# A change to a kernel

A Trainium2 kernel in Tile. Each change is traced through the code before it is run; then its result is given, and at the end why.

## The inputs

From the reference program:

~~~python
D_MODEL = 1024
BATCH = 1
SEQ = 2048
DEPTH = 1
DEC_BATCH = 8
DEC_SEQ = 16
PAST_LEN = 1024
CHUNK = 64
Q_BLOCK = 128
D_MIX = D_MODEL
SB_WIDTH = D_MIX // 2
SB_HEAD_DIM = 64
SB_HEADS = SB_WIDTH // SB_HEAD_DIM
HG_WIDTH = D_MIX - SB_WIDTH
HG_HEAD_DIM = 128
HG_HEADS = HG_WIDTH // HG_HEAD_DIM
SPLIT_WIDTHS = [SB_WIDTH] * 4 + [HG_WIDTH] * 4
D_IN = sum(SPLIT_WIDTHS)
DEEPNORM_ALPHA = (2 * DEPTH) ** 0.25
DEEPNORM_BETA = (8 * DEPTH) ** -0.25
LN_EPS = 1e-5
RMS_EPS = 1e-6
kernel_name = "stickbreak_hgrn2_deepnorm_stream_step"
_first_inputs = setup_inputs
_narrow_inputs = setup_inputs
~~~

The reference program's inputs, by name, type and shape:

~~~text
x_prompt: float32 [1, 2048, 1024]
x_sample: float32 [8, 16, 1024]
cache_k: float32 [1, 8, 8, 1024, 64]
cache_v: float32 [1, 8, 8, 1024, 64]
state_s: float32 [1, 8, 4, 128, 128]
w_in: float32 [1, 1024, 4096]
w_out: float32 [1, 1024, 1024]
lb_logits: float32 [2, 512]
hgrn_norm_g: float32 [1, 512]
ln_g: float32 [1, 1024]
ln_b: float32 [1, 1024]
~~~

## The kernel

This version passes the check below. Parts that the changes do not touch are left out, as marked.

~~~python
from contextlib import ExitStack
import numpy as np
import concourse.bass as bass
import concourse.tile as tile
from concourse import mybir
from concourse._compat import with_exitstack
F32 = mybir.dt.float32
F32R = mybir.dt.float32r
U8 = mybir.dt.uint8
AF = mybir.ActivationFunctionType
ALU = mybir.AluOpType
PSUM = bass.MemoryType.PSUM
DRAM = bass.MemoryType.DRAM
P = 128
DM = 1024
KT = DM // P
T = 2048
NB, TS = 8, 16
PAST = 1024
H, DH = 8, 64
HG, DG = 4, 128
ALPHA = 2.0 ** 0.25
LN_EPS = 1e-5
RMS_EPS = 1e-6
LEVELS = (1, 2, 4, 8, 16, 32, 64)
BLK = 32
EB = 2
PRE = 2
NL = LEVELS.index(BLK)
TW = 384
TX = T + P
CW = 512
PASSES = ((0, 4), (4, 6), (6, 8))
HRATE = 1.0
SRATE = 0.95
CRATE = 2
ORATE = 0.9
QA, KA, VA, GA, QH, FH, IH, GH = (512 * i for i in range(8))
def constants():
    i = np.arange(P)
    s, t = i[:, None], i[None, :]
    x = s ^ t
    lev = np.stack([(s < t) & (x >= m) & (x < 2 * m) for m in LEVELS[:NL]] + [s == t], 1)
# ... lines 44 to 53 left out
def stream_step_kernel(ctx: ExitStack, tc: tile.TileContext, x_prompt, x_sample, cache_k, cache_v, state_s,
# ... lines 55 to 59 left out
    mm, act, dve, pool, dma = nc.tensor.matmul, nc.scalar, nc.vector, nc.gpsimd, nc.sync
    ALLOC = lambda name, bufs=1, **k: tc.tile_pool(name=name, bufs=bufs, **({} if "space" in k and k["space"] == DRAM
                                                                             else {"reuse_waits": "tile"}), **k)
    f32 = lambda ap: ap.bitcast(F32)
    cst = ctx.enter_context(ALLOC("cst"))
    scr = ctx.enter_context(ALLOC("scr", space=DRAM))
    ident = cst.tile([P, P], F32, name="ident")
    dma.dma_start(ident, ident_d)
    ones = cst.tile([P, P], F32R, name="ones")
    pool.memset(f32(ones), 1.0)
    lev = cst.tile([P, NL + 1, P], U8, name="lev")
    hmask = cst.tile([P, H], F32, name="hmask")
    qT_d = scr.tile([4, 2, P, TX], F32, name="qT_d")
    kT_d = scr.tile([4, 2, P, TX], F32, name="kT_d")
    gT_d = scr.tile([4, P, TX], F32, name="gT_d")
    ks_d = scr.tile([P, 512], F32, name="ks_d")
    vs_d = scr.tile([P, 512], F32, name="vs_d")
    v_d = scr.tile([TX, H, P], F32, name="v_d")
    mx_d = [scr.tile([P, TX], F32, name=f"mx_d{e}") for e in range(KT)]
    nhalf = cst.tile([P, 4], F32, name="nhalf")
    pool.memset(nhalf, -0.5)
    vecs = cst.tile([P, 12], F32, name="vecs")
    lb = cst.tile([P, HG], F32, name="lb")
    oml = cst.tile([P, HG], F32, name="oml")
    ng = vecs[:, 8:12]
    def copy(eng, dst, src):
        if eng is act:
            act.copy(dst, src)
        elif eng is pool:
            pool.tensor_scalar(dst, src, 1.0, None, ALU.mult)
        else:
            eng.tensor_copy(dst, src)
    def split(eng_hi, eng_lo, hi, lo, src):
        copy(eng_hi, hi, src)
        eng_lo.tensor_tensor(lo, src, f32(hi), ALU.subtract)
    late = []
    def defer(fn, n=2):
        late.append([n, fn])
    def tick():
        for d in late:
            d[0] -= 1
        while late and late[0][0] <= 0:
            late.pop(0)[1]()
    def rsqrt(dst, src, scale, eps):
        pool.tensor_scalar(dst, src, scale, eps, ALU.mult, ALU.add)
        pool.tensor_tensor(dst, dst, nhalf[:, :dst.shape[1]], ALU.pow)
    def bc(ap, n):
        return ap.unsqueeze(2).to_broadcast([ap.shape[0], ap.shape[1], n])
    LZ = 3
    LS = 2
    SB = 2 * LZ + 2
    PB = 4
    GO = 1
# ... lines 113 to 115 left out
    for job, (h, g0, g1) in enumerate(jobs):
        first[job] = len(units)
        for G in range(g0, g1):
            first.setdefault((h, G // 2), len(units))
            nk = (2 * G + 2) * P
            for lo in range((nk - 1) // CW * CW, -1, -CW):
                units.append((job, G, lo, min(lo + CW, nk), lo + CW >= nk, lo == 0))
    NU = len(units)
    NS = 90
    HOLD = 1
    MG = 1
    SH0 = pool
    SH1 = dve
    KE = pool
    WE = dve
    SE = dve
    Ks, Vs, Qs, Gs, Os, U = {}, {}, {}, {}, {}, {}
    todo = {}
    later, later2, later3 = [], [], []
    def at(step, fn):
        todo.setdefault(max(step, -LZ - 9), []).append(fn)
    def load_k(job, i):
        h, g0, g1 = jobs[job]
        c = (g1 - 1) // 4 - i
        if c < 0:
            return
        if i == 0:
            Ks[job] = (wn if job == 0 else stk).tile([P, T], F32R, name="kst", tag="kst" if job else "wh")
        p, o = h // 2, (h % 2) * DH
        cs = slice(c * 1024, min((c + 1) * 1024, g1 * 256))
        for r in range(2):
            dma.dma_start(f32(Ks[job])[r * DH:(r + 1) * DH, cs], kT_d[p][r, o:o + DH, cs])
    def load_v(job, i):
        h, g0, g1 = jobs[job]
        c = (g1 - 1) // 4 - i
        if c < 0:
            return
        if i == 0:
            Vs[job] = stk.tile([P, 16, P], F32R, name="vst", tag="vst")
        b0, b1 = c * 8, min((c + 1) * 8, g1 * 2)
        dma.dma_start(f32(Vs[job])[:, b0:b1], v_d[b0 * P:b1 * P, h, :].rearrange("(b p) c -> p b c", p=P))
    def load_q(h, g):
        p, o = h // 2, (h % 2) * DH
        if h == g == 0:
            Qs["pre"] = wn.tile([P, 2, 2, 512], F32R, name="qr", tag="wl")
        q = Qs["pre"][:, g] if h == 0 and g < 2 else qk.tile([P, 2, 512], F32R, name="qr", tag="qr")
        cs = slice(g * 512, (g + 1) * 512)
        for r in range(2):
            dma.dma_start(f32(q)[r * DH:(r + 1) * DH], qT_d[p][:, o:o + DH, cs].rearrange("a d t -> d a t"))
        Qs[(h, g)] = q
    hg_ctx, wn_ctx = ExitStack(), ExitStack()
    wn = wn_ctx.enter_context(ALLOC("wn", side="right"))
    with ExitStack() as ph:
        E = lambda *a, **k: ph.enter_context(ALLOC(*a, **k))
        R = lambda *a, **k: hg_ctx.enter_context(ALLOC(*a, side="right", **k))
# ... lines 171 to 175 left out
        xr = E("xr", 2)
        ev = E("ev", 2)
        st = [[stp.tile([P, P], F32, name=f"st{h}_{j}") for j in range(3)] for h in range(HG)]
# ... lines 179 to 183 left out
        TILES = {0: [(0, 384), (384, 384), (768, 384)], 1: [(0, 384), (384, 384), (768, 256)]}
        def tok0(half, t):
            return T if half == 0 and t >= 1024 else half * 1024 + t
        def spans(half, t0, n):
            if half == 0 and t0 + n > 1024:
                return [(0, t0, 1024 - t0), (1024 - t0, T, t0 + n - 1024)]
            return [(0, half * 1024 + t0, n)]
        A = [(KA, 0), (QA, 0), (VA, 0), (GA, 0), (VA, 2), (KA, 1), (QA, 1), (GA, 1),
# ... lines 192 to 208 left out
        def load_raw(upto):
            while nload[0] < len(loads) and nload[0] < upto:
                i, c = loads[nload[0]]
                half, sec, j = order[i]
                c0 = sec + j * P
                if wide(sec):
                    r = wp.tile([P, 4, 2 * P], F32, name="wr", tag="wr")
                    dma.dma_start(r, w_in[0][c * 512:(c + 1) * 512, c0:c0 + 2 * P].rearrange("(k p) c -> p k c", p=P))
                else:
                    r = wp.tile([P, KT, P], F32, name="wr", tag="wr")
                    dma.dma_start(r, w_in[0][:, c0:c0 + P].rearrange("(k p) c -> p k c", p=P))
                raws[(i, c)] = r
                nload[0] += 1
# ... lines 222 to 225 left out
        def split_w(i):
# ... lines 227 to 230 left out
            hi = (wn if w else wp).tile([P, KT, m * P], F32R, name="wh", tag="wh", bufs=1 if w else 2)
            lo = (wn if w else wp).tile([P, KT, m * P], F32R, name="wl", tag="wl", bufs=1 if w else 2)
# ... lines 233 to 242 left out
        def load_x(half, b):
            if b >= (9 if half == 0 else 8) or (half, b) in xraw:
                return
            r = xr.tile([P, DM], F32, name=f"x{half}_{b}", tag="x")
            t = tok0(half, b * P)
            dma.dma_start(r, x_s if t == T else x_prompt[0, t:t + P, :])
            xraw[(half, b)] = r
        def prep_x(half, i):
            t0, n = TILES[half][i]
            xh = xt.tile([P, KT, TW], F32R, name="xh", tag=f"xh{i}")
            xl = xt.tile([P, KT, TW], F32R, name="xl", tag=f"xl{i}")
            xT[i] = xh, xl
            for b in range(t0 // P, (t0 + n) // P):
                load_x(half, b)
                load_x(half, b + 1)
                r = xraw[(half, b)]
                for k4 in range(2):
                    ps = pt.tile([P, 4, P], F32, name="xT", tag="pt")
                    for k in range(4):
                        c = (k4 * 4 + k) * P
                        nc.tensor.transpose(ps[:, k], r[:, c:c + P], ident)
                    o = b * P - t0
                    dst = lambda z: z[:, k4 * 4:k4 * 4 + 4, o:o + P]
                    split(act, dve, dst(xh), dst(xl), ps)
                    yield
        def pe_T(i, o, n, w):
            (wh, wl), (xh, xl) = w, xT[i]
            for k in range(KT):
                mm(o, wh[:, k], xh[:, k, :n], start=k == 0, stop=False)
                mm(o, wh[:, k], xl[:, k, :n], start=False, stop=False)
                mm(o, wl[:, k], xh[:, k, :n], start=False, stop=k == KT - 1)
                if k in (2, 5):
                    yield
        def pe_N(i, o, b, w):
            (wh, wl), (xh, xl) = w, xT[i]
            ts = slice(b * P, (b + 1) * P)
            for k in range(KT):
                mm(o, xh[:, k, ts], wh[:, k], start=k == 0, stop=False)
                mm(o, xh[:, k, ts], wl[:, k], start=False, stop=False)
                mm(o, xl[:, k, ts], wh[:, k], start=False, stop=k == KT - 1)
                if k == 3:
                    yield
        def silu_to(dst, o, n, scalar=None):
            sg = ev.tile([P, TW], F32, name="sg", tag="sg", bufs=1)
            act.activation(sg[:, :n], o, AF.Sigmoid)
            if scalar is None:
                dve.tensor_tensor(dst, o, sg[:, :n], ALU.mult)
            else:
                dve.scalar_tensor_tensor(dst, o, scalar, sg[:, :n], ALU.mult, ALU.mult)
        def evac_T(half, sec, j, i, o, n, hg):
# ... lines 293 to 301 left out
            else:
                e = ev.tile([P, TW], F32, name="ev", tag="ev")
# ... lines 304 to 306 left out
                else:
                    e2 = ev.tile([P, 2, TW], F32R, name="e2", tag="e2", bufs=EB)
# ... lines 309 to 319 left out
        def k_natural(half, j, t0, n, e):
            nb = n // P
            ps = pt.tile([P, 4, P], F32, name="kn", tag="pt")
            for b in range(nb):
                nc.tensor.transpose(ps[:, b], e[:, b * P:(b + 1) * P], ident)
            kn = ev.tile([P, 3, P], F32, name="kn", tag="kn")
            act.copy(kn[:, :nb], ps[:, :nb])
            defer(lambda: k_store(half, j, t0, n, kn))
        def k_store(half, j, t0, n, kn):
            for a, c, m in spans(half, t0, n):
                b0, bn = a // P, m // P
                if c == T:
                    dma.dma_start(ks_d[:, j * P:(j + 1) * P], kn[:, b0])
                    continue
                for hh in range(2):
                    dma.dma_start(k_prompt[0, 0, 2 * j + hh, c:c + m].rearrange("(b p) d -> p b d", p=P),
                                  kn[:, b0:b0 + bn, hh * DH:(hh + 1) * DH])
        def evac_N(half, sec, j, i, b, o, hg):
# ... lines 338 to 342 left out
            vt = ev.tile([P, 256], F32, name="vt", tag="kn")
            vs = ev.tile([P, 4, 2, DH], F32R, name="vs", tag="e2", bufs=EB)
# ... lines 345 to 349 left out
        def v_store(j, r0, vt, vs):
            if r0 < T:
                dma.dma_start(v_d[r0:r0 + P, 2 * j:2 * j + 4], f32(vs).rearrange("t h a d -> t h (a d)"))
            v3 = vt.rearrange("t (h d) -> t h d", d=DH)
            if r0 == T:
                dma.dma_start(vs_d[:, j * P:j * P + 256], vt)
            if r0 < T:
                dma.dma_start(v_prompt[0, 0, 2 * j:2 * j + 4, r0:r0 + P].rearrange("h t d -> t h d"), v3)
        def hgrn(half, h, hg, t0, nch):
# ... lines 359 to 365 left out
            if smp:
                s0 = xr.tile([P, NB, P], F32, name="s0", tag="x")
                dma.dma_start(s0, state_s[0, :, h].rearrange("b d e -> d b e"))
            kS = hw.tile([P, TW], F32, name="kS", tag="kS")[:, :n]
            dve.tensor_scalar(kS, f, -1.0, 1.0, ALU.mult, ALU.add)
            sc = hw.tile([P, 3, P], F32, name="sc", tag="sc")
            dp = hw.tile([P, TW], F32, name="dp", tag="kN")[:, :n]
            dh = hw.tile([P, TW], F32R, name="dh", tag="dh")[:, :n]
            dl = hw.tile([P, TW], F32R, name="dl", tag="dl")[:, :n]
# ... lines 375 to 378 left out
            def scores(k):
                ps = psc.tile([P, 4, P], F32, name="ps", tag="ps")
                for c in range(k):
                    mm(ps[:, c], ch(kS, c), ch(q, c), start=True, stop=True)
                return ps[:, :k]
            tot = f
            tot16 = None
            for li, m in enumerate(LEVELS):
                k = nch if m < TS else npr
                if m < BLK:
                    ps = scores(k)
                    dve.copy_predicated(sc[:, :k], lev[:, li:li + 1].to_broadcast([P, k, P]), ps)
                else:
                    ps = psc.tile([P, 4, P], F32, name="ps", tag="ps")
                    for s0_ in range(0, P, 2 * m):
                        for c in range(k):
                            mm(ps[s0_:s0_ + m, c, :m], kS[:, c * P + s0_:c * P + s0_ + m],
                               q[:, c * P + s0_ + m:c * P + s0_ + 2 * m], start=True, stop=True)
                    for s0_ in range(0, P, 2 * m):
                        dve.tensor_copy(sc[s0_:s0_ + m, :k, s0_ + m:s0_ + 2 * m], ps[s0_:s0_ + m, :k, :m])
                nn = k * P
                q4 = q[:, :nn].rearrange("p (b two m) -> p b two m", two=2, m=m)
# ... lines 401 to 404 left out
                nt = hw.tile([P, TW // 2 // m], F32, name=f"tot{m}", tag=f"tot{m}")[:, :nn // (2 * m)]
# ... lines 406 to 409 left out
                if m == 2:
                    copy(act, dh, dp)
                if m == 4:
                    pool.tensor_tensor(dl, dp, f32(dh), ALU.subtract)
                yield
            ps = psc.tile([P, 4, P], F32, name="ps", tag="ps")[:, :nch]
# ... lines 416 to 418 left out
            pk = pt.tile([P, 4, P], F32, name="pk", tag="pt")
            for c in range(nch):
                nc.tensor.transpose(pk[:, c], ch(kS, c), ident)
            kN = hw.tile([P, 3, P], F32, name="kN", tag="kN")
            act.copy(kN[:, :nch], pk[:, :nch])
            if smp:
                qz = xr.tile([P, NB, P], F32, name="qz", tag="x")
# ... lines 426 to 429 left out
            po = pho.tile([P, 4, P], F32, name="po", tag="po")
            pu = pt.tile([P, 4, P], F32, name="pu", tag="pt")
# ... lines 432 to 434 left out
            tmp = hw.tile([P, 2, P], F32, name="stt", tag="stt")
# ... lines 436 to 455 left out
            ms = hw.tile([P, 4], F32, name="ms", tag="ms")
            mo = hw.tile([P, 3, P], F32, name="mo", tag="mo")
# ... lines 458 to 460 left out
            rs = hw.tile([P, 4], F32, name="rs", tag="rs")
            rsqrt(rs[:, :nch], ms[:, :nch], 1.0 / DG, RMS_EPS)
            yield
            on = hw.tile([P, 3, P], F32, name="on", tag="on", bufs=1)
            dve.tensor_tensor(on[:, :nch], po[:, :nch], bc(rs[:, :nch], P), ALU.mult)
            yield
            pq = pt.tile([P, 4, P], F32, name="pq", tag="pt")
# ... lines 468 to 475 left out
            if smp:
# ... lines 477 to 480 left out
                for b in range(NB):
                    if b % 4 == 0:
                        pb = psc.tile([P, 4, P], F32, name="pb", tag="ps")
# ... lines 484 to 487 left out
        def small():
            levf = xr.tile([P, NB, P], F32, name="levf", tag="x")[:, :NL + 1]
            dma.dma_start(levf, levels_d)
            dma.dma_start(hmask, hmask_d)
            vraw = xr.tile([12, P], F32, name="vraw", tag="x")
            dma.dma_start(vraw[0:8, :], lb_logits.rearrange("r (h p) -> (r h) p", p=P))
            dma.dma_start(vraw[8:12, :], hgrn_norm_g[0].rearrange("(h p) -> h p", p=P))
            pool.tensor_copy(lev, levf)
            pv = pt.tile([P, 512], F32, name="pv", tag="pt")
            nc.tensor.transpose(pv[:, :12], vraw, ident[:12, :12])
            dve.tensor_copy(vecs, pv[:, :12])
            mx = cst.tile([P, HG], F32, name="lbmx")
            ee = cst.tile([P, 2, HG], F32, name="lbe")
            den = cst.tile([P, HG], F32, name="lbd")
            dve.tensor_tensor(mx, vecs[:, 0:4], vecs[:, 4:8], ALU.max)
            for r in range(2):
                dve.tensor_tensor(ee[:, r], vecs[:, 4 * r:4 * r + 4], mx, ALU.subtract)
            act.activation(ee, ee, AF.Exp)
            dve.tensor_tensor(den, ee[:, 0], ee[:, 1], ALU.add)
            dve.reciprocal(den, den)
            dve.tensor_tensor(lb, ee[:, 0], den, ALU.mult)
            dve.tensor_scalar(oml, lb, -1.0, 1.0, ALU.mult, ALU.add)
        chains = []
        credit = [0.0]
        def step_chain():
            if not chains:
                return False
            g = chains.pop(0)
            done = next(g[1], 0) == 0
            if not done:
                chains.insert(min(1, len(chains)), g)
            return True
        RATE = HRATE
        prep = []
        def run_prep(n):
            while prep and n:
                if next(prep[0], 0) == 0:
                    prep.pop(0)
                else:
                    n -= 1
        def weave(rate):
            tick()
            run_prep(1)
            credit[0] = min(credit[0] + rate, 2.0)
            while credit[0] >= 1.0 and step_chain():
                credit[0] -= 1.0
        def drain(upto):
            while any(c[0] <= upto for c in chains):
                step_chain()
                tick()
        def gen1(g):
            for _ in g:
                yield 1
        load_x(0, 0)
        load_raw(2)
        load_x(0, 1)
# ... lines 544 to 550 left out
        for i, (half, sec, j) in enumerate(order):
            hg = None
            if sec == IH:
                drain(4 * half + j - 2)
                for c in range(2):
                    ihs[j + c] = hp.tile([P, 9, P], F32, name="hi", tag="hi", bufs=3)
                hg = [ihs[j], ihs[j + 1]]
            elif sec in (FH, QH, GH):
                if sec == FH:
                    drain(4 * half + j - 2)
                    hgs[j] = {a: hp.tile([P, 3 * TW], F32, name=f"h{a}", tag=f"h{a}") for a in "qfg"}
# ... lines 562 to 573 left out
            for ti, (t0, n) in enumerate(TILES[half]):
                if wide(sec):
                    for b in range(n // P):
                        ps = pp.tile([P, 512], F32, name="pj", tag="pj")
                        o = ps[:, :256]
                        for _ in pe_N(ti, o, b, w):
                            weave(RATE)
                        evac_N(half, sec, j, ti, b, o, hg)
                        weave(RATE)
                else:
                    ps = pp.tile([P, 512], F32, name="pj", tag="pj")
                    o = ps[:, :n]
                    for _ in pe_T(ti, o, n, w):
                        weave(RATE)
                    for a in pend:
                        k_natural(*a)
                    pend = []
                    kn = evac_T(half, sec, j, ti, o, n, hg)
                    if kn:
                        pend.append(kn)
                    weave(RATE)
                if ti == (i == 0):
                    split_w(i + 1)
                elif ti == 1 and i + 2 < len(order):
                    load_raw(first_load[i + 2] + 2)
                if last:
                    prep.append(gen1(prep_x(1, ti)))
            if i == 0:
                small()
            if sec == GH:
                for t0, n in TILES[half]:
                    chains.append((4 * half + j, gen1(hgrn(half, j, hg, t0, n // P))))
        for a in pend:
            k_natural(*a)
        for _ in range(4):
            tick()
    with ExitStack() as ph:
        E = lambda *a, **k: ph.enter_context(ALLOC(*a, **k))
        stk = E("stk", 2)
        qk = E("qk", 2)
        row = E("row", 2)
        fix = E("fix")
        wtp = E("wtp", 4)
        pz = E("pz", 2, space=PSUM)
        smp_ctx = ExitStack()
        skr = smp_ctx.enter_context(ALLOC("skr"))
        tri16 = fix.tile([P, TS], F32, name="tri16")
        dma.dma_start(tri16, tri16_d)
        identr = fix.tile([P, P], F32R, name="identr")
        ntri = fix.tile([P, P], F32R, name="ntri")
        copy(pool, identr, ident)
        NK = 4
        keeps = [fix.tile([P, CW + 1], F32, name=f"keep{i}") for i in range(NK)]
        for t in keeps:
            pool.memset(t[:, CW:CW + 1], 1.0)
        dma.dma_start(keeps[0][:, :P], ntri_d)
        copy(pool, ntri, keeps[0][:, :P])
        SC = DH ** -0.5
        cnt = [0]
        def new_keep(ks):
            cnt[0] += 1
            return ks[cnt[0] % len(ks)]
        def scan(kp, wd, carry, pr):
            kr = kp[:, CW - wd:CW + 1][:, ::-1]
            dve.tensor_tensor_scan(pr[:, CW - wd:CW + 1][:, ::-1], kr, kr, carry, ALU.mult, ALU.bypass)
        def load_g(h, g):
            gt = qk.tile([P, 512], F32, name="gt", tag="gt", bufs=3)
            for r in range(2):
                dma.dma_start(gt[r * DH:(r + 1) * DH],
                              gT_d[h // 2][(h % 2) * DH:(h % 2 + 1) * DH, g * 512:(g + 1) * 512])
            Gs[(h, g)] = gt
# ... lines 645 to 655 left out
        def width(u, j):
            job, G, lo, hi, top, bot = units[u]
            h = jobs[job][0]
            return min(hi, (2 * G + j + 1) * P) - lo
        def z_part(u, j):
# ... lines 661 to 665 left out
            z = pz.tile([P, CW], F32, name="z", tag="pz")
# ... lines 667 to 672 left out
            s = row.tile([P, CW], F32, name="s", tag="s", bufs=SB)
# ... lines 674 to 680 left out
        def s_part(u, j):
            if u >= NU or u < 0:
                return
            job, G, lo, hi, top, bot = units[u]
            h = jobs[job][0]
            wd = width(u, j)
            s, kp = U[(u, j)]
            pr = row.tile([P, CW + 1], F32, name="pr", tag="pr", bufs=PB)
            scan(kp, wd, 1.0 if top else U[(u - 1, j)][1], pr)
            pool.tensor_tensor(s[:, :wd], s[:, :wd], pr[:, CW - wd + 1:CW + 1], ALU.mult)
            U[(u, j)] = [s, pr[:, CW - wd:CW - wd + 1]]
        pend_c = []
        hold = [0]
        def t_part(u, i):
            if u < 0:
                return
            job, G, lo, hi, top, bot = units[u]
            h = jobs[job][0]
            kb = hi // P - 2 - 2 * i
            if kb * P < lo:
                return
            diag = kb == 2 * G
            pt_ = pw.tile([P, 512], F32, name="wt", tag="pw")
            th = wtp.tile([P, 512], F32R, name="wh", tag="wh")
            tl = wtp.tile([P, 512], F32R, name="wl", tag="wl")
            cols = [(0, 0), (0, 1), (1, 1)] if diag else [(0, 0), (0, 1), (1, 0), (1, 1)]
            for x, (ii, j) in enumerate(cols):
                c = (kb + ii) * P - lo
                nc.tensor.transpose(pt_[:, x * P:(x + 1) * P], U[(u, j)][0][:, c:c + P], ident)
            nw = len(cols) * P
            copy(act, th[:, :nw], pt_[:, :nw])
            later.append(lambda: dve.tensor_tensor(tl[:, :nw], pt_[:, :nw], f32(th[:, :nw]), ALU.subtract))
            def c_part():
                if diag:
                    Os[(h, G)] = pa.tile([P, 512], F32, name="po", tag="po")
                o = Os[(h, G)][:, :256]
                v = Vs[job]
                for ii in range(2):
                    q = slice(P if diag and ii == 1 else 0, 256)
                    x = slice(256 * ii, 256 * ii + q.stop - q.start)
                    mm(o[:, q], v[:, kb + ii], th[:, x], start=diag and ii == 0, stop=False)
                    mm(o[:, q], v[:, kb + ii], tl[:, x], start=False, stop=kb == 0 and ii == 1)
                if kb == 0:
                    return (h, G)
            pend_c.append(c_part)
        def flush_c():
            r = pend_c.pop(0)() if pend_c else None
            if r:
                finish(*r)
                hold[0] = HOLD
        def finish(h, G):
# ... lines 732 to 734 left out
            mg = qk.tile([P, 256], F32, name="mg", tag="mg")
            gate = lambda: dve.tensor_tensor(mg, po[:, :256], gt[:, g0:g0 + 256], ALU.mult)
            t1 = qk.tile([DH, 256], F32, name="t1", tag="t1")
            mo = qk.tile([DH, 256], F32, name="mo", tag="mo", bufs=3)
# ... lines 739 to 747 left out
            def store():
                dma.dma_start(mx_d[h // 2][r:r + DH, G * 256:(G + 1) * 256], mo)
                done.add((h, G))
            defer(store, 4 + MG)
        def sample_init():
            for r, (q, k) in enumerate(((qsh, ksh), (qsl, ksl))):
                dma.dma_start(f32(q), qT_d[:, r, :, T:].rearrange("a p t -> p a t"))
                dma.dma_start(f32(k), kT_d[:, r, :, T:].rearrange("a p t -> p a t"))
            dma.dma_start(vs, vs_d)
            dma.dma_start(gs, gT_d[:, :, T:].rearrange("a p t -> p a t"))
            for t in qbd:
                pool.memset(f32(t), 0.0)
            yield
        kraws, vraws = {}, {}
        def load_ks(b, c):
            if b >= NB:
                return
            t = skr.tile([P, 4, H, DH], F32, name="kr", tag="kr", bufs=2)
            dma.dma_start(t, cache_k[0, b, :, c * CW:(c + 1) * CW].rearrange("h (p j) d -> p j h d", j=4))
            kraws[(b, c)] = t
        def load_vs(b, c, jh):
            t = sk.tile([P, H, 2, DH], F32, name="vr", tag="vr", bufs=2)
            dma.dma_start(t, cache_v[0, b, :, c * CW:(c + 1) * CW].rearrange(
                "h (p j) d -> p h j d", j=4)[:, :, 2 * jh:2 * jh + 2])
            vraws[(b, c, jh)] = t
        rows = {}
        Q = lambda t, p: t[:, p * P:(p + 1) * P]
        def sample_k(b, c):
            qh_, ql_ = qbd
            cs = slice(b * TS, (b + 1) * TS)
            if c == 1:
                blk = lambda t, a: t[a * DH:(a + 1) * DH, a * TS:a * TS + 640].rearrange(
                    "p (x y) -> p x y", y=160)[:, :, :TS]
                for a in range(2):
                    copy(act, blk(qh_, a), qsh[a * DH:(a + 1) * DH, :, cs])
                    copy(dve, blk(ql_, a), qsl[a * DH:(a + 1) * DH, :, cs])
                sn = sk.tile([P, P], F32, name="sn", tag="sn")
                pool.memset(sn, 0.0)
            load_ks(*((b, 0) if c == 1 else (b + 1, 1)))
            kr = kraws.pop((b, c))
            def z_add(p, kh, kl):
                mm(zs, Q(qh_, p), kh, start=p == 0, stop=False)
                mm(zs, Q(qh_, p), kl, start=False, stop=False)
                mm(zs, Q(ql_, p), kh, start=False, stop=p == 3)
            ks_ = []
            for p in range(4):
                pk = px.tile([P, 4, P], F32, name="pk", tag="px")
                for j in range(4):
                    nc.tensor.transpose(pk[:, j], kr[:, j, 2 * p:2 * p + 2].rearrange("p h d -> p (h d)"), ident)
                kh = sk.tile([P, 4, P], F32R, name="kh", tag="kh", bufs=4)
                kl = sk.tile([P, 4, P], F32R, name="kl", tag="kl", bufs=4)
# ... lines 799 to 803 left out
            zs = px.tile([P, 4, P], F32, name="zs", tag="px")
# ... lines 805 to 808 left out
            s = sk.tile([P, CW], F32, name="ss", tag="ss", bufs=2)
            act.activation(s.rearrange("q (p j) -> q p j", j=4), zs.rearrange("q j p -> q p j"),
                           AF.Sigmoid, scale=SC)
            rows[(b, c)] = s
            yield
            if c == 1:
                zn = px.tile([P, 512], F32, name="zn", tag="px")[:, :TS]
                for p in range(4):
                    mm(zn, Q(qh_, p), ksh[:, p, cs], start=p == 0, stop=False)
                    mm(zn, Q(qh_, p), ksl[:, p, cs], start=False, stop=False)
                    mm(zn, Q(ql_, p), ksh[:, p, cs], start=False, stop=p == 3)
                act.activation(sn[:, cs], zn, AF.Sigmoid, scale=SC)
                pool.tensor_tensor(sn[:, cs], sn[:, cs], tri16, ALU.mult)
                rows[b] = sn
            yield
        def row_keep(s, wd, name):
            kp = skeeps[name]
            SE.tensor_scalar(kp[:, CW - wd:CW], s, -1.0, 1.0, ALU.mult, ALU.add)
            return kp
        def row_scan(kp, wd, carry):
            pr = sk.tile([P, CW + 1], F32, name="spr", tag="spr", bufs=2)
            scan(kp, wd, carry, pr)
            return pr
        def w_t(w, nj):
            pt_ = px.tile([P, 4, P], F32, name="swt", tag="px")
            for j in range(nj):
                nc.tensor.transpose(pt_[:, j], w[:, j], ident)
            wt_ = sk.tile([P, 4, P], F32, name="swT", tag="swT", bufs=2)
            copy(act, wt_[:, :nj], pt_[:, :nj])
            return wt_
        so = {}
        def sample_r(b, c):
# ... lines 841 to 847 left out
            if c == 1:
                pn = row_scan(kn, P, 1.0)
                rows["carry"] = pn[:, CW - P:CW - P + 1]
                wn = sk.tile([P, 1, P], F32, name="swn", tag="swn")
# ... lines 852 to 857 left out
            w = sk.tile([P, 4, P], F32, name="sw", tag="sw", bufs=2)
# ... lines 859 to 862 left out
        def sample_v(b, c):
# ... lines 864 to 869 left out
            if c == 1:
                so[b] = ps1.tile([P, 512], F32, name="so", tag="so")
# ... lines 872 to 881 left out
        def sample_o(b):
            om = sk.tile([P, 4, P], F32, name="om", tag="om")
# ... lines 884 to 886 left out
            pse = px.tile([P, 4, P], F32, name="pse", tag="px")
            for p in range(4):
                nc.tensor.transpose(pse[:, p], om[:, p], ident)
            def gate():
                for a in range(2):
                    for p in range(4):
                        r, q = slice(a * DH, (a + 1) * DH), (2 * p + a) * TS
                        dve.tensor_tensor(ms_[r, p, b * TS:(b + 1) * TS], pse[r, p, q:q + TS],
                                          gs[r, p, b * TS:(b + 1) * TS], ALU.mult)
            later.append(gate)
            yield
        def all_samples():
            yield from sample_init()
            load_vs(0, 1, 0)
            load_vs(0, 1, 1)
            yield
            seq = [(b, c) for b in range(NB) for c in (1, 0)]
            for n in range(len(seq) + 3):
                live = []
                if n >= 3 and seq[n - 3][1] == 0:
                    live.append(sample_o(seq[n - 3][0]))
                for lag, stage in ((2, sample_v), (1, sample_r), (0, sample_k)):
                    if 0 <= n - lag < len(seq):
                        live.append(stage(*seq[n - lag]))
                while live:
                    live = [g for g in live if next(g, 0) is None]
                    yield
            for p in range(4):
                dma.dma_start(mx_d[p][:, T:], ms_[:, p])
        done = set()
        credit = [0.0]
        def run_later():
            now = later[:]
            later[:], later2[:], later3[:] = later2[:], later3[:], []
            for fn in now:
                fn()
        def run_steps(n0, n1, guest, rate):
            for n in range(n0, n1):
                for fn in todo.pop(n, []):
                    fn()
                for i in range(2):
                    run_later()
                    s_part(n + LS, i)
                    if 0 <= n < NU:
                        t_part(n, i)
                    if n >= -LZ:
                        z_part(n + LZ, i)
                    if hold[0]:
                        hold[0] -= 1
                    elif pend_c:
                        while len(pend_c) > 2 or n >= NU and pend_c:
                            flush_c()
                            if hold[0]:
                                break
                    tick()
                    if n >= -LZ:
                        credit[0] += rate
                    while credit[0] >= 1:
                        next(guest, None)
                        credit[0] -= 1
        def last_chains():
            while step_chain():
                yield
        at(-LZ - 9, lambda: load_ks(0, 1))
        run_steps(-LZ - 9, 0, last_chains(), CRATE)
        while step_chain():
            tick()
        for _ in range(4):
            tick()
        hg_ctx.close()
        pw = E("pw", 2, space=PSUM)
        px = E("px", 2, space=PSUM)
        pa = E("pa", 1, space=PSUM)
        ps1 = E("ps1", 1, space=PSUM)
        sk = smp_ctx.enter_context(ALLOC("sk"))
        qsh = sk.tile([P, 4, P], F32R, name="qsh")
        qsl = sk.tile([P, 4, P], F32R, name="qsl")
        gs = sk.tile([P, 4, P], F32, name="gs")
        ksh = sk.tile([P, 4, P], F32R, name="ksh")
        ksl = sk.tile([P, 4, P], F32R, name="ksl")
        vs = sk.tile([P, 512], F32, name="vs")
        ms_ = sk.tile([P, 4, P], F32, name="ms_")
        skeeps = [sk.tile([P, CW + 1], F32, name="skp0"), sk.tile([P, CW + 1], F32, name="skp1")]
        for t in skeeps:
            pool.memset(t[:, CW:], 1.0)
        QW = 4 * 160 + 32
        qbd = [sk.tile([P, QW], F32R, name=f"qbd{i}") for i in range(2)]
        at(first[1], wn_ctx.close)
        def new_rows(h):
            for src, dst in ((ks_d, k_sample), (vs_d, v_sample)):
                dma.dma_start(dst[0, :, h], src[:, h * DH:(h + 1) * DH].rearrange("(b t) d -> b t d", t=TS))
        for h in range(H):
            at(NS + 4 * h, lambda h=h: new_rows(h))
        guest = all_samples()
        credit[0] = 0.0
        run_steps(0, NS, guest, SRATE)
        for _ in guest:
            run_later()
        smp_ctx.close()
        wo = E("wo")
        mp = E("mp")
        io = E("io", 2)
        pools = [mp, io]
        woh = wo.tile([P, KT, DM], F32R, name="woh")
        wol = wo.tile([P, KT, DM], F32R, name="wol")
        lng = wo.tile([P, DM], F32, name="lng")
        lnb = wo.tile([P, DM], F32, name="lnb")
        xs_f = x_sample.rearrange("b t d -> (b t) d")
        ysf = y_sample.rearrange("b t d -> (b t) d")
        L = {}
        def load_wo():
            for e in range(KT):
                r = io.tile([P, DM], F32, name="wor", tag="xr", bufs=3)
                dma.dma_start(r, w_out[0, e * P:(e + 1) * P, :])
                yield
                split(act, dve if e % 2 else pool, woh[:, e], wol[:, e], r)
                yield
            dma.dma_start(lng, ln_g.to_broadcast([P, DM]))
            dma.dma_start(lnb, ln_b.to_broadcast([P, DM]))
        BLKS = [16] + list(range(16))
        def ready(k):
            return BLKS[k] == 16 or all((h, BLKS[k] // 2) in done for h in range(H))
        def out_load(k):
            if k >= len(BLKS) or k in L or not ready(k):
                return
            blk = BLKS[k]
            ms = []
            for hf in range(2):
                m = pools[0].tile([P, 4, P], F32, name="mt", tag=f"mt{hf}")
                for e in range(4):
                    dma.dma_start(m[:, e], mx_d[4 * hf + e][:, blk * P:(blk + 1) * P])
                ms.append(m)
            L[k] = {"m": ms}
        def out_x(k):
            if k not in L or "x" in L[k]:
                return
            blk = BLKS[k]
            x = pools[1].tile([P, DM], F32, name="xr", tag="xr", bufs=3)
            dma.dma_start(x, xs_f if blk == 16 else x_prompt[0, blk * P:(blk + 1) * P, :])
            L[k]["x"] = x
        def out_split(k, hf):
            if k not in L or hf in L[k]:
                return
            mh = pools[0].tile([P, 4, P], F32R, name="mh", tag=f"mh{hf}")
            ml = pools[0].tile([P, 4, P], F32R, name="ml", tag=f"ml{hf}")
            split(act, pool, mh, ml, L[k]["m"][hf])
            L[k][hf] = mh, ml
        def out_proj():
            yield from load_wo()
            for k, blk in enumerate(BLKS):
# ... lines 1037 to 1050 left out
                bs = io.tile([P, 2, 6], F32, name="bs", tag="bs")
                for c in range(2):
                    cs = slice(c * 512, (c + 1) * 512)
                    ps = px.tile([P, 512], F32, name="py", tag="px")
# ... lines 1055 to 1075 left out
        def run_tail():
            if tails:
                tails.pop(0)()
        def add_x(x, bs, c, cs, ps):
            dve.scalar_tensor_tensor(x[:, cs], x[:, cs], ALPHA, ps, ALU.mult, ALU.add)
            dve.bn_stats(bs[:, c], x[:, cs])
        def norm(blk, x, bs):
            mv = io.tile([P, 2], F32, name="mv", tag="mv")
            rd = io.tile([P, 1], F32, name="rd", tag="rd")
            def stats():
                dve.bn_aggr(mv, bs)
                rsqrt(rd, mv[:, 1:2], 1.0, LN_EPS)
            def center(cs, eng):
                if eng is dve:
                    dve.scalar_tensor_tensor(x[:, cs], x[:, cs], mv[:, 0:1], lng[:, cs], ALU.subtract, ALU.mult)
                else:
                    dve.tensor_scalar(x[:, cs], x[:, cs], mv[:, 0:1], rd, ALU.subtract, ALU.mult)
                    pool.tensor_tensor(x[:, cs], x[:, cs], lng[:, cs], ALU.mult)
            def shift(cs, eng):
                if eng is dve:
                    dve.scalar_tensor_tensor(x[:, cs], x[:, cs], rd, lnb[:, cs], ALU.mult, ALU.add)
                else:
                    pool.tensor_tensor(x[:, cs], x[:, cs], lnb[:, cs], ALU.add)
            def store(cs):
                dma.dma_start(ysf[:, cs] if blk == 16 else y_prompt[0, blk * P:(blk + 1) * P, cs], x[:, cs])
            h0, h1 = slice(0, 512), slice(512, DM)
# ... lines 1102 to 1104 left out
            def both():
                shift(h0, SH0)
                shift(h1, SH1)
# ... lines 1108 to 1118 left out
        for _ in range(4):
            tick()
        for _ in guest:
            run_later()
_INS = ["x_prompt", "x_sample", "cache_k", "cache_v", "state_s", "w_in", "w_out", "lb_logits", "hgrn_norm_g",
        "ln_g", "ln_b"]
_OUTS = [(1, T, DM), (NB, TS, DM), (1, 1, H, T, DH), (1, 1, H, T, DH), (1, 1, HG, DG, DG),
         (1, NB, H, TS, DH), (1, NB, H, TS, DH), (1, NB, HG, DG, DG)]
def kernel(**inputs):
# ... lines 1128 to 1131 left out
    for name, a in [(n, np.ascontiguousarray(inputs[n])) for n in _INS] + list(constants().items()):
        arrays[f"in_{name}"] = a
        args.append(nc.dram_tensor(f"in_{name}", a.shape, mybir.dt.from_np(a.dtype), kind="ExternalInput").ap())
    for i, shape in enumerate(_OUTS):
        args.append(nc.dram_tensor(f"out_{i}", shape, F32, kind="ExternalOutput").ap())
# ... lines 1137 to 1141 left out
~~~

## The check

Each version is built for the chip and then run in the instruction-level simulator with its race detector on. The run must end, and the outputs must be finite and agree with the reference within bounds. A version can fail by a data race, a semaphore race, a deadlock, NaN or inf, wrong values, a read of memory that it has not written, or a refusal by the build. The simulator fills memory that was never written with NaN and refuses most reads of bytes that still belong to an earlier tile. Tile gives a tile its slot at its first write; tiles of one tag take their slots in the order in which the code first writes them, while other ready work may be reordered; a deadlock over slots is found when the kernel is built.

## Change 1, to the kernel above

~~~diff
--- before.py
+++ after.py
@@ -25,6 +25,11 @@
 LEVELS = (1, 2, 4, 8, 16, 32, 64)
 BLK = 32
 EB = 2
+C0 = -4
+W0 = 4
+WC = 512
+WY = 1
+KS0 = 0
 PRE = 2
 NL = LEVELS.index(BLK)
 TW = 384
@@ -32,7 +37,7 @@
 CW = 512
 PASSES = ((0, 4), (4, 6), (6, 8))
 HRATE = 1.0
-SRATE = 0.95
+SRATE = 0.9
 CRATE = 2
 ORATE = 0.9
 QA, KA, VA, GA, QH, FH, IH, GH = (512 * i for i in range(8))
@@ -65,6 +70,8 @@
     scr = ctx.enter_context(ALLOC("scr", space=DRAM))
     ident = cst.tile([P, P], F32, name="ident")
     dma.dma_start(ident, ident_d)
+    identr = cst.tile([P, P], F32R, name="identr")
+    ntri = cst.tile([P, P], F32R, name="ntri")
     ones = cst.tile([P, P], F32R, name="ones")
     pool.memset(f32(ones), 1.0)
     lev = cst.tile([P, NL + 1, P], U8, name="lev")
@@ -72,6 +79,7 @@
     qT_d = scr.tile([4, 2, P, TX], F32, name="qT_d")
     kT_d = scr.tile([4, 2, P, TX], F32, name="kT_d")
     gT_d = scr.tile([4, P, TX], F32, name="gT_d")
+    zn_d = scr.tile([NB * (TS * H * P + TS)], F32, name="zn_d")
     ks_d = scr.tile([P, 512], F32, name="ks_d")
     vs_d = scr.tile([P, 512], F32, name="vs_d")
     v_d = scr.tile([TX, H, P], F32, name="v_d")
@@ -122,6 +130,7 @@
                 units.append((job, G, lo, min(lo + CW, nk), lo + CW >= nk, lo == 0))
     NU = len(units)
     NS = 90
+    W3 = NS + 2
     HOLD = 1
     MG = 1
     SH0 = pool
@@ -387,13 +396,16 @@
                 k = nch if m < TS else npr
                 if m < BLK:
                     ps = scores(k)
-                    dve.copy_predicated(sc[:, :k], lev[:, li:li + 1].to_broadcast([P, k, P]), ps)
                 else:
                     ps = psc.tile([P, 4, P], F32, name="ps", tag="ps")
                     for s0_ in range(0, P, 2 * m):
                         for c in range(k):
                             mm(ps[s0_:s0_ + m, c, :m], kS[:, c * P + s0_:c * P + s0_ + m],
                                q[:, c * P + s0_ + m:c * P + s0_ + 2 * m], start=True, stop=True)
+                def keep_scores():
+                    if m < BLK:
+                        dve.copy_predicated(sc[:, :k], lev[:, li:li + 1].to_broadcast([P, k, P]), ps)
+                        return
                     for s0_ in range(0, P, 2 * m):
                         dve.tensor_copy(sc[s0_:s0_ + m, :k, s0_ + m:s0_ + 2 * m], ps[s0_:s0_ + m, :k, :m])
                 nn = k * P
@@ -402,6 +414,7 @@
                 t3 = tot[:, :nn // m].rearrange("p (b two) -> p b two", two=2)
                 dve.tensor_tensor(q4[:, :, 1], q4[:, :, 1], bc(t3[:, :, 0], m), ALU.mult)
                 dve.tensor_tensor(k4[:, :, 0], k4[:, :, 0], bc(t3[:, :, 1], m), ALU.mult)
+                keep_scores()
                 nt = hw.tile([P, TW // 2 // m], F32, name=f"tot{m}", tag=f"tot{m}")[:, :nn // (2 * m)]
                 dve.tensor_tensor(nt, t3[:, :, 0], t3[:, :, 1], ALU.mult)
                 tot = nt
@@ -492,7 +505,12 @@
             vraw = xr.tile([12, P], F32, name="vraw", tag="x")
             dma.dma_start(vraw[0:8, :], lb_logits.rearrange("r (h p) -> (r h) p", p=P))
             dma.dma_start(vraw[8:12, :], hgrn_norm_g[0].rearrange("(h p) -> h p", p=P))
+            nt_raw = xr.tile([P, P], F32, name="nt_raw", tag="x")
+            dma.dma_start(nt_raw, ntri_d)
             pool.tensor_copy(lev, levf)
+            copy(pool, identr, ident)
+            copy(pool, ntri, nt_raw)
+            yield
             pv = pt.tile([P, 512], F32, name="pv", tag="pt")
             nc.tensor.transpose(pv[:, :12], vraw, ident[:12, :12])
             dve.tensor_copy(vecs, pv[:, :12])
@@ -538,9 +556,10 @@
         def gen1(g):
             for _ in g:
                 yield 1
+        consts = small()
         load_x(0, 0)
+        load_x(0, 1)
         load_raw(2)
-        load_x(0, 1)
         pend = []
         prep.extend(gen1(prep_x(0, i)) for i in range(3))
         run_prep(2)
@@ -585,6 +604,8 @@
                     o = ps[:, :n]
                     for _ in pe_T(ti, o, n, w):
                         weave(RATE)
+                    if i == 1 and ti == 0:
+                        next(consts, None)
                     for a in pend:
                         k_natural(*a)
                     pend = []
@@ -599,7 +620,7 @@
                 if last:
                     prep.append(gen1(prep_x(1, ti)))
             if i == 0:
-                small()
+                next(consts)
             if sec == GH:
                 for t0, n in TILES[half]:
                     chains.append((4 * half + j, gen1(hgrn(half, j, hg, t0, n // P))))
@@ -619,15 +640,10 @@
         skr = smp_ctx.enter_context(ALLOC("skr"))
         tri16 = fix.tile([P, TS], F32, name="tri16")
         dma.dma_start(tri16, tri16_d)
-        identr = fix.tile([P, P], F32R, name="identr")
-        ntri = fix.tile([P, P], F32R, name="ntri")
-        copy(pool, identr, ident)
         NK = 4
         keeps = [fix.tile([P, CW + 1], F32, name=f"keep{i}") for i in range(NK)]
         for t in keeps:
             pool.memset(t[:, CW:CW + 1], 1.0)
-        dma.dma_start(keeps[0][:, :P], ntri_d)
-        copy(pool, ntri, keeps[0][:, :P])
         SC = DH ** -0.5
         cnt = [0]
         def new_keep(ks):
@@ -690,6 +706,7 @@
             pool.tensor_tensor(s[:, :wd], s[:, :wd], pr[:, CW - wd + 1:CW + 1], ALU.mult)
             U[(u, j)] = [s, pr[:, CW - wd:CW - wd + 1]]
         pend_c = []
+        wn_ = [0]
         hold = [0]
         def t_part(u, i):
             if u < 0:
@@ -700,7 +717,8 @@
             if kb * P < lo:
                 return
             diag = kb == 2 * G
-            pt_ = pw.tile([P, 512], F32, name="wt", tag="pw")
+            wn_[0] += 1
+            pt_ = (ps1 if u >= W3 and wn_[0] % 3 == 0 else pw).tile([P, 512], F32, name="wt", tag="so" if u >= W3 and wn_[0] % 3 == 0 else "pw")
             th = wtp.tile([P, 512], F32R, name="wh", tag="wh")
             tl = wtp.tile([P, 512], F32R, name="wl", tag="wl")
             cols = [(0, 0), (0, 1), (1, 1)] if diag else [(0, 0), (0, 1), (1, 0), (1, 1)]
@@ -758,6 +776,22 @@
             for t in qbd:
                 pool.memset(f32(t), 0.0)
             yield
+            for g in range(2):
+                zn = px.tile([P, 4, P], F32, name="zn", tag="px")
+                for i in range(4):
+                    h = 4 * g + i
+                    a, p = slice(h % 2 * DH, h % 2 * DH + DH), h // 2
+                    mm(zn[:, i], qsh[a, p], ksh[a, p], start=True, stop=False)
+                    mm(zn[:, i], qsh[a, p], ksl[a, p], start=False, stop=False)
+                    mm(zn[:, i], qsl[a, p], ksh[a, p], start=False, stop=True)
+                s = sk.tile([P, CW], F32, name="ss", tag="ss", bufs=2)
+                act.activation(s.rearrange("p (h t) -> p h t", t=P), zn, AF.Sigmoid, scale=SC)
+                dma.dma_start(zn_d[:P * H * P].rearrange("(p x) -> p x", p=P)[:, g * CW:(g + 1) * CW], s)
+            yield
+            zv = zn_d.rearrange("(b x) -> b x", b=NB)[:, :TS * H * P].rearrange("b (t x) -> b t x", t=TS)
+            for h in range(H):
+                dma.dma_start(snc[h * TS:(h + 1) * TS], zv[:, :, h * P:h * P + TS].rearrange("b t s -> t b s"))
+            later.append(lambda: pool.tensor_tensor(snc, snc, tri16.unsqueeze(1).to_broadcast([P, NB, TS]), ALU.mult))
         kraws, vraws = {}, {}
         def load_ks(b, c):
             if b >= NB:
@@ -783,6 +817,8 @@
                     copy(dve, blk(ql_, a), qsl[a * DH:(a + 1) * DH, :, cs])
                 sn = sk.tile([P, P], F32, name="sn", tag="sn")
                 pool.memset(sn, 0.0)
+                pool.tensor_copy(sn[:, cs], snc[:, b])
+                rows[b] = sn
             load_ks(*((b, 0) if c == 1 else (b + 1, 1)))
             kr = kraws.pop((b, c))
             def z_add(p, kh, kl):
@@ -811,15 +847,6 @@
                            AF.Sigmoid, scale=SC)
             rows[(b, c)] = s
             yield
-            if c == 1:
-                zn = px.tile([P, 512], F32, name="zn", tag="px")[:, :TS]
-                for p in range(4):
-                    mm(zn, Q(qh_, p), ksh[:, p, cs], start=p == 0, stop=False)
-                    mm(zn, Q(qh_, p), ksl[:, p, cs], start=False, stop=False)
-                    mm(zn, Q(ql_, p), ksh[:, p, cs], start=False, stop=p == 3)
-                act.activation(sn[:, cs], zn, AF.Sigmoid, scale=SC)
-                pool.tensor_tensor(sn[:, cs], sn[:, cs], tri16, ALU.mult)
-                rows[b] = sn
             yield
         def row_keep(s, wd, name):
             kp = skeeps[name]
@@ -947,7 +974,7 @@
         def last_chains():
             while step_chain():
                 yield
-        at(-LZ - 9, lambda: load_ks(0, 1))
+        at(KS0, lambda: load_ks(0, 1))
         run_steps(-LZ - 9, 0, last_chains(), CRATE)
         while step_chain():
             tick()
@@ -965,6 +992,7 @@
         ksh = sk.tile([P, 4, P], F32R, name="ksh")
         ksl = sk.tile([P, 4, P], F32R, name="ksl")
         vs = sk.tile([P, 512], F32, name="vs")
+        snc = sk.tile([P, NB, TS], F32, name="snc")
         ms_ = sk.tile([P, 4, P], F32, name="ms_")
         skeeps = [sk.tile([P, CW + 1], F32, name="skp0"), sk.tile([P, CW + 1], F32, name="skp1")]
         for t in skeeps:
@@ -978,7 +1006,7 @@
         for h in range(H):
             at(NS + 4 * h, lambda h=h: new_rows(h))
         guest = all_samples()
-        credit[0] = 0.0
+        credit[0] = C0
         run_steps(0, NS, guest, SRATE)
         for _ in guest:
             run_later()
@@ -995,12 +1023,24 @@
         ysf = y_sample.rearrange("b t d -> (b t) d")
         L = {}
         def load_wo():
+            raw = {}
+            def load(e):
+                if e < KT:
+                    raw[e] = io.tile([P, DM], F32, name="wor", tag="xr", bufs=3)
+                    dma.dma_start(raw[e], w_out[0, e * P:(e + 1) * P, :])
+            load(0)
+            load(1)
+            for _ in range(W0):
+                yield
             for e in range(KT):
-                r = io.tile([P, DM], F32, name="wor", tag="xr", bufs=3)
-                dma.dma_start(r, w_out[0, e * P:(e + 1) * P, :])
-                yield
-                split(act, dve if e % 2 else pool, woh[:, e], wol[:, e], r)
-                yield
+                load(e + 2)
+                for c in range(0, DM, WC):
+                    h, l, r = (t[:, c:c + WC] for t in (woh[:, e], wol[:, e], raw[e]))
+                    eng = (dve, pool)[(e + c // WC) % 2]
+                    copy(act, h, r)
+                    later.append(lambda eng=eng, h=h, l=l, r=r: eng.tensor_tensor(l, r, f32(h), ALU.subtract))
+                    for _ in range(WY):
+                        yield
             dma.dma_start(lng, ln_g.to_broadcast([P, DM]))
             dma.dma_start(lnb, ln_b.to_broadcast([P, DM]))
         BLKS = [16] + list(range(16))
~~~

### Trace

1. Hunks in order.
- New constants `C0=-4`, `W0=4`, `WC=512`, `WY=1`, `KS0=0`; `SRATE` 0.95 to 0.9.
- `identr`, `ntri` move from `fix` to `cst`.
- DRAM scratch `zn_d`, `NB*(TS*H*P+TS)` floats.
- `W3 = NS + 2 = 92`.
- `hgrn`: the copy of `ps` into `sc` becomes `keep_scores()`, called after the `q4`/`k4` multiplies.
- `small` becomes a generator; a third tag `x` tile `nt_raw`; the `identr`/`ntri` copies move in; a `yield` precedes the `vraw` transpose.
- Loads reordered; `next(consts)` at the end of i=0, `next(consts, None)` at i=1, ti=0.
- The `ntri` staging through `keeps[0]` is removed.
- `t_part`: every third `pt_` for u≥92 comes from `ps1`, tag `so`.
- `sample_init`: scores for all heads in `zn` (tag `px`), sigmoid into `ss`, round trip through `zn_d` into `snc`, deferred mask.
- `sample_k`: `sn[:, cs]` copied from `snc[:, b]`; old `zn` block removed.
- `load_ks(0, 1)` moves to step 0; `snc` added to `sk`; `credit[0] = -4`.
- `load_wo`: prefetch on tag `xr` (bufs=3), subtract deferred through `later`.

2. `keep_scores`. It reads `ps`, `m`, `k`, `li` and is called in the same trip, before the `yield`. The matmuls read `kS` and `q` before the in-place multiplies in trace order, and `ps` is untouched by those multiplies. The copy gives the same values.

3. Tag `x`, `xr = E("xr", 2)`. Part one writes `levf`, `vraw`, `nt_raw` in that order. Can `nt_raw` get a slot? `levf` is released after `pool.tensor_copy(lev, levf)`, which needs only its own DMA, so `nt_raw` takes that slot. `vraw` is held until its transpose, traced after `pe_T` of i=1, ti=0. That `pe_T` needs weights and `xT[0]`, not an `x` slot. Chains that take `s0`/`qz` start only at `sec == GH`, and `order` begins IH, FH. `vecs`, `lb`, `oml` are written before `evac_T` of i=1, whose FH section reads `lb` and `oml`. The i=1 section is FH, so the non-wide branch is taken and part two runs. No cycle appears in the printed lines.

4. `identr` and `ntri` are written at the end of i=0 and read in the attention phase, far later. `keeps[0][:, :P]` loses a write that was only staging; `z_part` is partly left out. `load_ks(0,1)` at step 0: `run_steps(-12, 0)` stops at -1, and `run_steps(0, NS)` pops `todo[0]` before any guest step, so `kraws[(0,1)]` exists at the pop.

5. `zn_d` indexing. Size 8·(16·8·128+16) = 8·16400 = 131200. Written: the first P·H·P = 131072, row p = b·16+t at p·1024, column h·128+s'. Read: b·16400 + t·1024 + h·128 + s = (16b+t)·1024 + h·128 + 16b + s. That is the diagonal block of batch b. Largest read: 7·16400+15·1024+896+15 = 131071, inside the written part. The destination `snc[h*16:(h+1)*16]` is [t, b, s], matching `"b t s -> t b s"`. `zn_d` is a pool tile, so Tile tracks the DRAM write before the read.

6. Order of the mask. `later.append(mask)` is traced in the third `next` of `all_samples`, followed by two `load_vs` and a `yield`. The fourth `next` runs `sample_k(0,1)`, which copies `snc[:, 0]`. Could both fall in one sub-step with no `run_later()` between? Credit starts at -4 and gains 0.9: -3.1, -2.2, -1.3, -0.4, 0.5, 1.4 (next), 0.4→1.3 (next), 0.3→1.2 (next), 0.2→1.1 (next). The remainder is below 1 and the gain 0.9, so one `next` per sub-step, and `run_later()` opens each sub-step. The mask is traced before the copy. Both run on GpSimd over the same partitions per core, and Tile records the dependency. `snc`, `qsh`, `ksh` are bound before `guest` starts.

7. The `zn` matmuls. `zn` is [128, 4, 128] fp32, 2048 B per partition, one bank. For g=0: i=0, h=0, `a`=0:64, p=0; i=1, h=1, `a`=64:128, p=0; i=2, `a`=0:64, p=1; i=3, `a`=64:128. Both operands `qsh[a, p]`, `ksh[a, p]` start at partition 0 or 64, K=64, output on all 128 partitions. Accumulation: each group's three matmuls are issued before the next `start=True`, which clears bits but not data, and the columns are disjoint. That part closes.

8. Do the groups collide in the bank? The Trainium skill's "TensorE: Matmul & The Clock Gate" states that the row tile follows the operands' start partition and that matmuls in distinct row groups run concurrently, starting about 4 ns apart. So i=0 is row tile 0 and i=1 is row tile 64. The Trainium skill's "PSUM — Partial Sum Buffer" states that different row tiles may not access one bank at once, that software must synchronise them, and that such a pair raised the collision error in measurement. Here the third matmul of i=0 and the first of i=1 are neighbours on the TensorE queue, writing the same bank and all four quadrants. Is there a wait between them? Tile gives two TensorE instructions queue order only, and this case is the one it leaves to the author. All inputs are loaded before i=0, so no data wait separates them. The pair recurs at i=1→2, i=2→3 and again for g=1. The removed block used `Q(qh_, p)` on all 128 partitions and had no row tiles. The m=32 HGRN matmuls use full-K `kS` and differ by column tile only. The new loop holds an unordered same-bank pair of PSUM writes.

9. `ss` and `px` slots. Two `zn` in `px` (2 bufs), two `s` in `ss` (bufs=2), each released by its activation or DMA with no dependence on later tiles. ScalarE reads PSUM and writes SBUF, which is legal.

10. `ps1`, tag `so`, one slot. For u≥92 the samples have been drained by `for _ in guest: run_later()` after step 89. `pt_` is released by the `th` copy and the `tl` subtract at the next `run_later()`; the next `so` tile comes three `t_part` calls later. The shape [128, 512] matches, so no bank is added.

11. `load_wo`. `raw[0]`, `raw[1]` load, then `raw[2]` at e=0: three slots. At e=1 `raw[3]` waits for `raw[0]`, whose last subtract was appended before the previous `yield`. With at most one `next` per sub-step at `ORATE` 0.9, it is traced before `load(3)`. At e=6, 7 no load. The subtract for e=7, c=512 runs one sub-step later; its first reader in `out_proj` is left out. Engines and operands are SBUF only. Space grows by 1 KiB in `cst` and 512 B in `sk`; the totals cannot be formed.

12. Weighing. Steps 2–6 and 9–11 close on printed lines. The one fault standing is step 8: alternate 64-row tiles writing one PSUM bank with only queue order, met early in the sample phase on every schedule. The forecast is a PSUM bank conflict reported as a data race. A pass remains possible if the detector accepts queue order there, and a space refusal is less likely.

Verdict before the run: it fails with a data race (chance of passing: 30 in 100).

### Result

The version failed with a data race.

~~~text
PsumBankConflict: PSUM bank conflict (core 0): PE WRITE(zn_10611) and the earlier PE WRITE(zn_10611) both use PSUM bank 4, partitions 0-31, and nothing orders them: the earlier instruction is PE instruction #6304 and engine PE is only synchronized with PE instructions through #6284. PSUM collision: two Tensor Engine matmuls from different row tiles (stationary operands at SBUF partitions 0 and 64, tiling mode 64x128) write the same PSUM bank quadrant (partitions 0-127 and 0-127) without ordering. The PE array runs different row tiles of one tiling mode concurrently; on trn2 this is NRT error 1004 (PSUM_COLLISION) at 4 or more fp32 columns per matmul and silently wrong sums at 1-2 columns.
Prior Instruction I-10614 :  PE Matmult wait:S[DMAHW6_49]>=816 out=[dt.float32@zn_10611_set:[[512, 128], [1, 128]]] in=[dt.float32r@ksh_10454_set:[[512, 64], [1, 128]], dt.float32r@qsl_10452_set:[[512, 64], [1, 128]]] start_tensor_calc=False stop_tensor_calc=True tile_size=(64, 128) tile_position=(0, 0) 
Current Instruction I-10615 :  PE Matmult out=[dt.float32@zn_10611_set+128:[[512, 128], [1, 128]]] in=[dt.float32r@ksh_10454_set+32768:[[512, 64], [1, 128]], dt.float32r@qsh_10451_set+32768:[[512, 64], [1, 128]]] start_tensor_calc=True stop_tensor_calc=False tile_size=(64, 128) tile_position=(64, 0) 
~~~

## Trying a fix

Step 8 found it: I-10614 ends head 0 at `tile_position=(0, 0)`, I-10615 opens head 1 at (64, 0), both in `zn_10611`, bank 4. Here each `zn` tile can be written by one row tile: grouping heads by parity gives that, and the `snc` reads must follow the new column order.

~~~diff
--- before.py
+++ after.py
@@ -780,5 +780,5 @@
                 zn = px.tile([P, 4, P], F32, name="zn", tag="px")
                 for i in range(4):
-                    h = 4 * g + i
+                    h = 2 * i + g
                     a, p = slice(h % 2 * DH, h % 2 * DH + DH), h // 2
                     mm(zn[:, i], qsh[a, p], ksh[a, p], start=True, stop=False)
@@ -791,5 +791,6 @@
             zv = zn_d.rearrange("(b x) -> b x", b=NB)[:, :TS * H * P].rearrange("b (t x) -> b t x", t=TS)
             for h in range(H):
-                dma.dma_start(snc[h * TS:(h + 1) * TS], zv[:, :, h * P:h * P + TS].rearrange("b t s -> t b s"))
+                c = (h % 2 * 4 + h // 2) * P
+                dma.dma_start(snc[h * TS:(h + 1) * TS], zv[:, :, c:c + TS].rearrange("b t s -> t b s"))
             later.append(lambda: pool.tensor_tensor(snc, snc, tri16.unsqueeze(1).to_broadcast([P, NB, TS]), ALU.mult))
         kraws, vraws = {}, {}
~~~

The g=0 tile now takes heads 0, 2, 4, 6 from partition 0 and the g=1 tile heads 1, 3, 5, 7 from partition 64, in the two `px` slots. Head h sits in block 4·(h%2) + h//2, which the read uses, so its last index stays 131071. No space or tile is added. The remaining risk is a fault later in the run that the abort hid, in the scratch round trip or `load_wo`; a pass is likely. Chance of passing: 82 in 100.

The patched version passed the check.

The run confirms the patch in the simulator (the patched version was not run on a chip). It cures the fault: each `zn` tile is written by one row tile, and the two tiles lie in separate `px` slots, with no wait added between matmuls. Nothing of the change is given up; only the order of the heads in the `zn` tiles and in `zn_d` differs. The later fault that the forecast allowed for did not show.

## Why change 1 failed

The deciding rule comes from the Trainium skill's "PSUM — Partial Sum Buffer": different row tiles must not write one bank quadrant together, and software has to order them; disjoint columns do not help. Before the change, the `zn` matmuls took `Q(qh_, p)` over all 128 partitions, so no second row tile existed.

A chip would be harmed: that page reports error 1004 from 4 fp32 columns per matmul, and these write 128 (not run on a chip).

The trace in hindsight. Step 8 decided it, naming the reported pair: the third matmul of i=0 and the first of i=1.

One clause in step 8 is false: "All inputs are loaded before i=0". I-10614, inside i=0, still carries `wait:S[DMAHW6_49]>=816`, likely for `qsl`. The conclusion stands, because I-10615 has no wait.

The counts in steps 5, 6, 7 and 11 recompute correctly.

The runs settle both doubts of step 12: queue order is not accepted across row tiles, and the build found space.

Step 3 rested on left-out lines (`order`, `evac_T`), step 4 on `z_part`, and step 11 on `out_proj` and the `run_steps` call that drives it. So the claim in step 12 that steps 2–6 and 9–11 close on printed lines is false for these three. The trace named no second fault, and the patched version showed none in the check.

To carry over. When new matmuls slice their operands at different start partitions (here 0 and 64), list which PSUM bank each row tile writes. Matmuls of different row tiles of one tiling mode that would write the same bank quadrant need separate PSUM tiles, or a wait or an explicit drain that orders them, whether or not they are neighbours, and even when their columns are disjoint.
